# A change to a kernel

A Trainium2 kernel in raw Bass. Each change is traced through the code before it is run; then its result is given, and at the end why.

## The inputs

From the reference program:

~~~python
D_MODEL = 1024
BATCH = 1
SEQ = 512
DEPTH = 1
MEM_TOKENS = 256
N_MEM_HEADS = 4
DH_MEM = 128
MEM_WIDTH = N_MEM_HEADS * DH_MEM
N_DIFF_HEADS = 8
DH_DIFF = 64
DIFF_Q_WIDTH = N_DIFF_HEADS * 2 * DH_DIFF
DIFF_V_WIDTH = N_DIFF_HEADS * 2 * DH_DIFF
Q_BLOCK = 128
POOL_WINDOWS = (2, 4, 8, 16)
POOL_GROUPS = len(POOL_WINDOWS)
POOL_GROUP_WIDTH = 128
POOL_WIDTH = POOL_GROUPS * POOL_GROUP_WIDTH
N_BRANCHES = 3
IN_COLS = 2 * DIFF_Q_WIDTH + DIFF_V_WIDTH + POOL_WIDTH + MEM_WIDTH + N_BRANCHES * D_MODEL
D_FF = 2816
CONV_WIDTH = 3
NORM_EPS = 1e-6
DEPTH_2 = 2
GRID_W = 64
CTX_LEN = 256
HEAD_DIM = 64
ROPE_THETA = 10000.0
EPS = 1e-6
NEG_INF = -1e30
ATTN_SCALE = HEAD_DIM ** -0.5
A_HEADS = 8
A_KV_HEADS = 2
B_HEADS = 8
B_KV_HEADS = 2
B_WINDOW = 128
C_WIDTH = 512
C_CONV = 31
D_HEADS = 8
NA_KH = 8
NA_KW = 16
A_Q = A_HEADS * HEAD_DIM
A_KV = A_KV_HEADS * HEAD_DIM
B_Q = B_HEADS * HEAD_DIM
B_KV = B_KV_HEADS * HEAD_DIM
D_W = D_HEADS * HEAD_DIM
EVEN_IN = sum(EVEN_WIDTHS)
def setup_inputs(seed=0):
    out = dict(first_inputs(seed))
    for name, value in second_inputs(seed + 1).items():
        if name != "x":
            out[name + "_2"] = value
    return out
def setup_inputs(seed=0):
    import zlib
    import numpy as np
    out = dict(_drawn_inputs(seed))
    spreads = {}
    factors = {'lambda_k1': 3.181,
     'lambda_q2': 3.335,
     'norm_mem': 8.0,
     'conv_b': 3.311,
     'ctx_2': 5.928,
     'mod_b_2': 8.0,
     'norm_g_2': 8.0,
     'a_q_gain_2': 8.0,
     'a_k_gain_2': 8.0,
     'b_sink_2': 8.0,
     'c_dw_b_2': 42.828,
     'c_ln_g_2': 22.424,
     'c_ln_b_2': 57.481,
     'd_rpb_2': 8.0}
    for name, (base, spread) in spreads.items():
        noise = np.random.default_rng([zlib.crc32(name.encode()), seed]).standard_normal(out[name].shape)
        drawn = base * np.exp(spread * noise) if base else spread * noise
        out[name] = __import__('jax').numpy.asarray(drawn.astype(out[name].dtype))
    for name, factor in factors.items():
        out[name] = (out[name] * factor).astype(out[name].dtype)
    return out
~~~

## The kernel

This version passes the check below. Parts that the changes do not touch are left out, as marked.

~~~python
import math
from contextlib import contextmanager
import numpy as np
import concourse.bass as bass
from concourse import mybir
from concourse.alu_op_type import AluOpType as ALU
F32 = mybir.dt.float32
F32R = mybir.dt.float32r
ACT = mybir.ActivationFunctionType
AX = mybir.AxisListType.X
P = 128
EPS = 1e-6
D_MODEL, SEQ, MEM, CTX = 1024, 512, 256, 256
DT = D_MODEL // P
NB = SEQ // P
CB = CTX // P
ALL = CTX + SEQ
DIFF_HEADS, DIFF_DH = 8, 64
MEM_HEADS = 4
# ... lines 20 to 22 left out
D_FF, FT = 2816, 2816 // P
# ... lines 24 to 26 left out
CT = 512 // P
MASKED = -1e30
LARGE = 3e38
MOD_COLS = 256
# ... lines 31 to 36 left out
    at, places = 0, {}
    for name, n in ROWS.items():
        places[name] = at
# ... lines 40 to 76 left out
    q_col, k_col, _, used = near_columns()
# ... lines 78 to 96 left out
        self.at = {e: n + 1 for n, e in enumerate(self.events)}
# ... lines 98 to 101 left out
    def by(self, *event):
        event = event if len(event) > 1 else event[0]
        assert self.n < len(self.events) and self.events[self.n] == event, (self.name, event, self.events[self.n:self.n + 2])
        self.n += 1
        return self.sem, 1
ONE = lambda n: [1] * n
GATED_POOL = [1, 1, 2] * 4
JOBS = [("up_", ONE(4)), ("q", ONE(8)), ("k", ONE(8)), ("v", [0, 4] * 4), ("pg", GATED_POOL), ("qm", ONE(4)), ("km", ONE(4)),
        ("vm", [0, 2] * 2), ("agt", ONE(16)), ("mg", GATED_POOL), ("wo", ONE(8)), ("up", ONE(44)), ("dn", ONE(24)),
        ("qA", ONE(4)), ("kA", ONE(1)), ("vA", ONE(1)), ("kB", ONE(1)), ("qB", ONE(4)),
        ("vB", ONE(1)), ("ag", ONE(4)), ("bg", ONE(4)), ("wo2", ONE(8)),
        ("u0", ONE(4)), ("u1", ONE(4)), ("dq", ONE(4)), ("dk", ONE(4)), ("dv", [0, 6] * 2), ("dg", ONE(4)), ("cg", ONE(4)),
        ("wo3", ONE(8))]
# ... lines 115 to 123 stand in the diff
    return [(name, i) for i in range(start, n)]
def taken(table):
    return [(job, u) for job, pattern in table.items() for u, c in enumerate(pattern) if c != "-"]
def build(nc, a):
    PE, ACTE, DVE, POOL, SP = nc.tensor, nc.scalar, nc.vector, nc.gpsimd, nc.sync
    base = [(nc.sbuf_base + 63) // 64 * 64]
    def sb(name, shape, dt=F32):
        size = 4 * int(np.prod(shape[1:]))
        at = base[0]
        base[0] += (size + 63) // 64 * 64
        return nc.alloc_sbuf_tensor_at(name, shape, dt, offset=at)
# ... lines 135 to 137 left out
    xT = sb("x_T", [P, DT, SEQ])
    hhi, hlo = sb("h_hi", [P, DT, SEQ], F32R), sb("h_lo", [P, DT, SEQ], F32R)
    C0 = base[0]
    chi, clo = sb("c_hi", [P, DT, CTX], F32R), sb("c_lo", [P, DT, CTX], F32R)
    places, n_groups = row_places()
    cols = sb("cols", [P, n_groups * P])
# ... lines 144 to 150 stand in the diff
    modT = sb("mod_T", [P, 2, 24, 2])
    R0 = base[0]
    R_END = nc.sbuf_usable_end
    def region(at):
        pos = [at]
        def put(name, shape, dt=F32):
            size = 4 * int(np.prod(shape[1:]))
            t = nc.alloc_sbuf_tensor_at(name, shape, dt, offset=pos[0])
            pos[0] += (size + 63) // 64 * 64
            put.end = pos[0]
            assert put.end <= R_END, (name, put.end, R_END)
            return t
        return put
    ps = nc.alloc_psum_tensor("ps", [P, 8 * 512], F32)
    def bank(b, n=512, off=0, parts=P):
        return ps[0:parts, b * 512 + off:b * 512 + off + n]
# ... lines 167 to 169 left out
    def f(ap):
        return ap.bitcast(F32)
    eps = small[:, 0:1]
# ... lines 173 to 178 left out
    zero1 = small[:, 20:21]
    slopes = small[:, 24:32]
    sm = small[:, 48:80]
    hs, hrms = small[:, 96:128], small[:, 128:160]
    gsc = small[:, 160:192].rearrange("p (n t) -> p n t", n=4)
# ... lines 184 to 187 left out
    put = region(R0)
# ... lines 189 to 196 left out
    put = region(R0 + 16384)
    ahi, alo = put("a_hi", [P, DT, SEQ], F32R), put("a_lo", [P, DT, SEQ], F32R)
    yT = region(R0)("y_T", [P, DT, SEQ])
    put = region(F0)
    mhi, mlo = put("m_hi", [P, DT, MEM], F32R), put("m_lo", [P, DT, MEM], F32R)
    xin2 = region(F0)("x_again", [P, NB, D_MODEL])
    put = region(G0)
# ... lines 204 to 208 left out
    put = region(G0)
# ... lines 210 to 212 left out
    put = region(G0)
    kmT = put("km_T", [P, MEM_HEADS, MEM])
    vm = put("vm", [P, CB, MEM_HEADS * P])
    mod_sums = [[region(H0)("mod_sums0", [P, 2, MOD_COLS]), region(F0)("mod_sums0_odd", [P, 2, MOD_COLS])],
                [nc.alloc_sbuf_tensor_at("mod_sums1", [P, 2, MOD_COLS], F32, offset=C0 - 2048),
                 region(R0 + 90112)("mod_sums1_odd", [P, 2, MOD_COLS])]]
    min_ = region(H0 + 2048)("mem_in", [P, CB, D_MODEL])
    om = region(H0 + 2048)("om", [P, NB, MEM_HEADS * P])
    put = region(C0)
    xjunk = [put(f"x_squares{n}", [P, D_MODEL]) for n in range(4)]
    mod_raw = [nc.alloc_sbuf_tensor_at(f"mod_raw{p}", [P, DT * MOD_COLS], F32, offset=C0 + p * 8192) for p in range(2)]
    put = region(C0)
    sc2 = [put(f"diff_s{n}", [P, 2, SEQ]) for n in range(3)]
    aT = [put(f"diff_aT{n}", [P, SEQ]) for n in range(2)]
    put = region(C0)
# ... lines 228 to 231 left out
    put = region(R0)
    fhi, flo = put("f_hi", [P, FT, SEQ], F32R), put("f_lo", [P, FT, SEQ], F32R)
    put = region(C0)
    cbuf = [put(f"conv{n}", [P, SEQ]) for n in range(4)]
    gel = [put(f"gel{n}", [P, SEQ]) for n in range(2)]
    up_scale = put("up_scale", [P, SEQ])
# ... lines 238 to 243 stand in the diff
    kk_ = {x_: put(f"k_{x_}", [P, ALL]) for x_ in "AB"}
    kx_ = {x_: put(f"k_crossed_{x_}", [P, ALL]) for x_ in "AB"}
    v3 = {x_: put(f"v_{x_}", [P, ALL // P, P]) for x_ in "AB"}
    WORK2 = put.end
# ... lines 248 to 250 left out
    put = region(WORK2)
# ... lines 252 to 261 left out
    put = region(GATED_AT)
# ... lines 263 to 267 left out
    put = region(O0)
# ... lines 269 to 276 left out
    put = region(C0)
# ... lines 278 to 280 left out
    put = region(oend)
# ... lines 282 to 284 left out
    put = region(R0)
    dbias += [put(f"bias{n}", [P, W2]) for n in range(2, 4)]
    assert put.end <= O0
    put = region(O0 + 4 * CT * (SEQ + 2 * PADC + 2 + SEQ + SEQ))
    ohi, olo = put("o_hi", [P, DT, SEQ], F32R), put("o_lo", [P, DT, SEQ], F32R)
    put = region(C0)
    sg = [put(f"sg{n}", [P, SEQ]) for n in range(2)]
    pg = [put(f"pg{n}", [P, SEQ]) for n in range(2)]
# ... lines 293 to 299 stand in the diff
        wdiag[n] = put(f"diag_{n}", [P, width])
        wsq[n] = [put(f"square_{n}{i}", [P, width]) for i in range(2)]
# ... lines 302 to 304 left out
    for n, at in SUM_AT.items():
        put = region(at)
# ... lines 307 to 313 stand in the diff
    signals = []
    def signal(name, events):
        signals.append(Signal(nc, name, events))
        return signals[-1]
    first_chunk, n_chunks, chunk_last, round_after, n_tiles = {}, 0, [], {}, {}
    for job, ends in JOBS:
        first_chunk[job], u = n_chunks, 0
# ... lines 321 to 342 left out
    ctx_landed = nc.alloc_semaphore("ctx_landed")
# ... lines 344 to 353 left out
    chunk_lo = signal("chunk_lo", range(n_chunks))
    tile_done = signal("tile_done", [e for job, _ in JOBS for e in each(job, n_tiles[job])])
    freed_act = signal("freed_act", taken(BY_ACT))
    freed_dve = signal("freed_dve", taken(BY_DVE))
# ... lines 358 to 364 left out
    fm_turned = signal("fm_turned", each("c", DT))
    fm_act = signal("fm_act", each("c", DT))
    lam_summed = signal("lam_summed", ["sum", "row", "cols"])
    lam_exp = signal("lam_exp", [0])
    lam_spread = signal("lam_spread", [0])
# ... lines 370 to 390 stand in the diff
    maxed = signal("maxed", units)
# ... lines 392 to 423 left out
    product = signal("product", mods)
    mod_set = signal("mod_set", mods)
# ... lines 426 to 446 left out
    ffn_lo = signal("ffn_lo", range(FT))
# ... lines 448 to 483 left out
    def in_ring(name, tiles, emptied, banks=(0, 1, 2, 3)):
        for u in range(tiles):
            b = banks[u % len(banks)]
            BANK[name, u], BEFORE[name, u] = b, holder.get(b)
            EMPTIED[name, u] = emptied(u)
            holder[b] = (name, u)
# ... lines 490 to 502 left out
    in_ring("om", 4, lambda u: [ts_lo("om", u)], (2, 3))
    in_ring("mg", 16, by_table("mg"), TWO)
    in_ring("wo", 8, by_table("wo"))
# ... lines 506 to 512 stand in the diff
    in_ring("kB", 1, lambda u: [kv_taken("B", 0)], (0,))
    in_ring("qB", 4, by_table("qB"), (1, 0))
    in_ring("vB", 1, lambda u: [kv_taken("B", 1)], (6,))
    in_ring("wo2", 8, by_table("wo2"), (0, 1, 2))
    for name, n in (("u0", 4), ("u1", 4), ("dq", 4), ("dk", 4), ("dv", 12), ("cg", 4), ("wo3", 8)):
        in_ring(name, n, by_table(name), dict(dk=TWO, dv=(1, 3), cg=(1, 2, 3, 0)).get(name, (0, 1, 2, 3)))
    def ring_bank(name, u):
        return BANK[name, u]
    def wait_bank(name, u):
        if BEFORE[name, u]:
            for s in EMPTIED[BEFORE[name, u]]:
                PE.wait_ge(*s)
    def act_step(ins):
        ins.then_inc(act_chain, 1)
        chained["act"] += 1
    def act_after():
        ACTE.wait_ge(act_chain, chained["act"])
    def dve_step(ins):
        ins.then_inc(dve_chain, 1)
        chained["dve"] += 1
# ... lines 533 to 539 stand in the diff
    w_in, ev, od = a["w_in"][0], a["ev_w_in_2"][0], a["od_w_in_2"][0]
    D = D_MODEL
    def at_cols(w, start, end, width=P, r0=0, r1=D_MODEL):
        return [(w[r0:r1, c:c + width], (r1 - r0) // P, width) for c in range(start, end, width)]
    FF = D_FF
    SOURCES = dict(
        qm=at_cols(w_in, 3584, 4096), up_=at_cols(w_in, 3072, 3584), km=at_cols(a["w_mem_kv"][0], 0, 512),
        vm=at_cols(a["w_mem_kv"][0], 512, 1024), q=at_cols(w_in, 0, 1024), k=at_cols(w_in, 1024, 2048),
        v=at_cols(w_in, 2048, 3072), wo=at_cols(a["w_out"][0], 0, 1024),
        agt=[c for j in range(0, 1024, 256)
             for c in at_cols(w_in, 4096 + j, 4352 + j) + at_cols(a["w_attn_branch"][0], j, j + 256)],
        mg=[c for j in range(0, 1024, 256)
            for c in at_cols(w_in, 6144 + j, 6400 + j) + at_cols(a["w_mem_branch"][0], j, j + 256, 256, 0, 512)],
        pg=[c for j in range(0, 1024, 256)
            for c in at_cols(w_in, 5120 + j, 5376 + j) + at_cols(a["w_pool_branch"][0], j, j + 256, 256, 0, 512)],
        up=[c for i in range(FF // 256) for h in (0, FF) for c in at_cols(a["w_up"][0], h + 256 * i, h + 256 * i + 256)],
        dn=[c for t in range(8) for k in range(3)
            for c in at_cols(a["w_down"][0], P * t, P * t + P, P, 8 * k * P, min(8 * k + 8, FT) * P)],
        qA=at_cols(ev, 0, 512), qB=at_cols(ev, 1280, 1792), kA=at_cols(ev, 512, 640), vA=at_cols(ev, 640, 768), kB=at_cols(ev, 1792, 1920), vB=at_cols(ev, 1920, 2048),
        ag=at_cols(ev, 768, 1280), bg=at_cols(ev, 2048, 2560), wo2=at_cols(a["ev_w_out_2"][0], 0, 1024),
        u0=at_cols(od, 0, 256) + at_cols(od, 512, 768), u1=at_cols(od, 256, 512) + at_cols(od, 768, 1024),
        dq=at_cols(od, 1536, 2048), dk=at_cols(od, 2048, 2560), dv=at_cols(od, 2560, 3072), dg=at_cols(od, 3072, 3584),
        cg=at_cols(od, 1024, 1536), wo3=at_cols(a["od_w_out_2"][0], 0, 1024))
    CHUNKS = [c for job, _ in JOBS for c in SOURCES[job]]
    assert len(CHUNKS) == n_chunks
    def sp_chunk(c):
        src, kt, n = CHUNKS[c]
# ... lines 567 to 579 left out
        src = a["mod_w_2"][layer][:, m * MOD_COLS:(m + 1) * MOD_COLS]
        SP.dma_start(mod_raw[m % 2][:].rearrange("p (k n) -> p k n", k=DT),
                     src.rearrange("(k p) n -> p k n", p=P)).then_inc(mod_landed[m % 2], 16)
    def act_round(c):
        if c >= n_chunks:
            return
        p, n = c % PLACES, CHUNKS[c][1] * CHUNKS[c][2]
        ACTE.wait_ge(chunk_landed[p], 16 * (c // PLACES + 1))
        if c >= PLACES:
            ACTE.wait_ge(*tile_done(*chunk_last[c - PLACES]))
        ACTE.activation(whi[:, p, 0:n], raw[:, p, 0:n], ACT.Copy).then_inc(*chunk_hi.by(c))
    def pool_windows():
# ... lines 592 to 601 left out
        for g, w in enumerate(POOL_WINDOWS):
# ... lines 603 to 615 left out
            POOL.wait_ge(pool_step, steps[0])
            POOL.tensor_tensor(upT[:, g, POOL_PAD:], cur[:, POOL_PAD:], upT[:, g, POOL_PAD:],
                               ALU.subtract).then_inc(*windows.by(g))
            POOL.wait_ge(*windows(g))
            yield
    def pool_squares():
        total = wdiag["h2"][:]
        for t in range(1, DT):
            POOL.wait_ge(*squared("h2", t))
# ... lines 625 to 635 stand in the diff
            if c >= first_chunk["q"] + 4:
                next(means, None)
# ... lines 638 to 641 left out
    def chunk_views(c):
        _, kt, n = CHUNKS[c]
        return [t[:, c % PLACES, 0:kt * n].rearrange("p (k n) -> p k n", k=kt) for t in (whi, wlo)]
# ... lines 645 to 647 left out
    def mm3(out, whi_, wlo_, xhi_, xlo_, first, last, flip=False):
        for n, (w, x) in enumerate(((wlo_, xhi_), (whi_, xlo_), (whi_, xhi_))):
            l, r = (x, w) if flip else (w, x)
            ins = PE.matmul(out, l, r, start=first and n == 0, stop=last and n == 2)
        return ins
    def pe_idle(n, operand, b):
        for _ in range(n):
            PE.matmul(bank(b), operand[:, 0:P], operand[:, 0:SEQ])
    def pe_tile(job, u, xs, hi, lo, kt, ready=None, order=None):
        b = ring_bank(job, u)
        wait_bank(job, u)
        for n, (xh, xl, tok_) in enumerate(xs):
# ... lines 660 to 670 left out
    def pe_gemm(job, xs, ready=None, after_tile=None, first=0, order=None):
# ... lines 672 to 719 left out
    def dve_take(job, evict, long=lambda u: False):
        for u in range(n_tiles[job]):
            if long(u):
                yield
            evict(u)
            yield
# ... lines 726 to 738 left out
    def act_copy(job, u, dst, src, scale=1.0):
        ACTE.wait_ge(*tile_done(job, u))
        ACTE.activation(dst, src, ACT.Copy, scale=scale).then_inc(*freed_act.by(job, u))
    def dve_copy(job, u, dst, src, scale=None):
# ... lines 743 to 747 left out
    def run(steps):
        for _ in steps:
            pass
    X = [(hhi, hlo, SEQ)]
    M = [(mhi, mlo, MEM)]
    C = [(chi, clo, CTX)]
    XC = X + C
    TOKENS = dict(vm=[(mhi, mlo, b) for b in range(CB)], v=[(hhi, hlo, b) for b in range(NB)],
                  dv=[(chi, clo, b) for b in range(CB)] + [(hhi, hlo, b) for b in range(NB)])
    T_COPIED = dict(qm=(qmT, SEQ, 0, P ** -0.5), up_=(upT, SEQ, POOL_PAD, None), km=(kmT, MEM, 0, None))
    def act_copied(job):
        dst, n, at, scale = T_COPIED[job]
# ... lines 760 to 764 left out
        dst, n, at, scale = T_COPIED[job]
# ... lines 766 to 769 left out
    def act_tokens(job, dst, every=False):
# ... lines 771 to 775 left out
    def dve_tokens(job, dst):
        def evict(u):
            p, n = divmod(u, len(TOKENS[job]))
# ... lines 779 to 794 stand in the diff
            wait_bank(name, t)
            for k in range(NB):
                ins = PE.transpose(bank(ring_bank(name, t), P, k * P), block(t, k), ident[:])
            ins.then_inc(*ts_turned.by(name, t))
    def act_token_to_split(name, hi, n, gain=None):
        for t in range(n):
            ACTE.wait_ge(*ts_turned(name, t))
            if gain is None:
                ACTE.activation(hi[:, t, :], bank(ring_bank(name, t)), ACT.Copy).then_inc(*ts_hi.by(name, t))
            else:
                ACTE.activation(hi[:, t, :], bank(ring_bank(name, t)), ACT.Identity, scale=gain,
                                bias=zero1).then_inc(*ts_hi.by(name, t))
    def dve_token_to_split(name, hi, lo, n, gain=None):
        for t in range(n):
            DVE.wait_ge(*ts_hi(name, t))
            if gain is None:
                DVE.tensor_tensor(lo[:, t, :], bank(ring_bank(name, t)), f(hi[:, t, :]),
                                  ALU.subtract).then_inc(*ts_lo.by(name, t))
            else:
                DVE.scalar_tensor_tensor(lo[:, t, :], bank(ring_bank(name, t)), gain, f(hi[:, t, :]),
                                         ALU.mult, ALU.subtract).then_inc(*ts_lo.by(name, t))
    def act_squares(name, src, ready):
        for t in range(DT):
            ready(t)
# ... lines 819 to 826 stand in the diff
                                start=t == 0 and b == 0, stop=t == DT - 1, skip_group_check=True)
            ins.then_inc(*sqsum.by(name, t))
    def act_squares_summed(name, src):
        ACTE.activation(wdiag[name][:], src[:, 0, :], ACT.Square).then_inc(*squared.by(name, 0))
        for t in range(1, DT):
            if t >= 3:
                ACTE.wait_ge(*summed(name, t - 2))
            ACTE.activation(wsq[name][t % 2][:], src[:, t, :], ACT.Square).then_inc(*squared.by(name, t))
    def dve_squares_summed(name):
        for t in range(1, DT):
            DVE.wait_ge(*squared(name, t))
            if t >= 2:
                DVE.wait_ge(*summed(name, t - 1))
            DVE.tensor_tensor(wdiag[name][:], wdiag[name][:], wsq[name][t % 2][:],
                              ALU.add).then_inc(*summed.by(name, t))
    def sum_bank(name):
        return 4 if name == "c1" else 7
    def pe_sum_of_sum(name, sum_, last):
        PE.wait_ge(*last)
        nb = tokens(name) // P
        for b in range(nb):
            ins = PE.matmul(bank(sum_bank(name), 1, b), sum_[:, b * P:(b + 1) * P], ones[:, 0:1], start=b == 0, stop=True,
                            skip_group_check=True)
        ins.then_inc(*sqsum.by(name, DT - 1))
    def act_rms(name, preload=True, then=ACT.Exp):
        nb = tokens(name) // P
        if preload:
            ACTE.preload_act_table(ACT.Sqrt)
        ACTE.wait_ge(*sqsum(name, DT - 1))
        ACTE.activation(statistics(name)[0][:, 0:nb], bank(sum_bank(name), nb), ACT.Sqrt, scale=1.0 / D_MODEL,
                        bias=eps).then_inc(*rms.by(name))
        if then:
            ACTE.preload_act_table(then)
    def dve_rstd(name):
        nb = tokens(name) // P
        DVE.wait_ge(*rms(name))
        DVE.reciprocal(statistics(name)[1][:, 0:nb], statistics(name)[0][:, 0:nb]).then_inc(*rstd.by(name))
    def dve_diag(name):
        nb = tokens(name) // P
        DVE.wait_ge(*rstd(name))
        for b in range(nb):
            ins = DVE.scalar_tensor_tensor(wdiag[name][:, b * P:(b + 1) * P], ident[:], statistics(name)[1][:, b:b + 1],
                                           ones[:], ALU.mult, ALU.mult)
        ins.then_inc(*diag.by(name))
    def pe_spread(name, b):
        PE.wait_ge(*diag(name))
        PE.matmul(bank(b, tokens(name)), ones[:], wdiag[name][:]).then_inc(*spread.by(name))
    def strips(ap):
        return ap.rearrange("p (c r) -> p c r", r=8)
    def grid(ap):
# ... lines 877 to 886 stand in the diff
            else:
                ACTE.activation(to(hi[:, t, 0:n]), of(wtmp[name][t % 3][:]), ACT.Identity,
                                bias=shift_of(t)).then_inc(*n_hi.by(name, t))
    def dve_apply(name, src, hi, lo, b, gain_of, shift_of=None):
# ... lines 891 to 983 left out
        rms_, _ = statistics(name)
# ... lines 985 to 990 left out
        rms_, rstd_ = statistics(name)
# ... lines 992 to 1067 left out
        DVE.tensor_scalar(nsink, bank(4, 8, 1), -1.0, None, ALU.mult).then_inc(*lam_summed.by("cols"))
    def pe_first_projections():
        pe_x()
        up_ = pe_gemm("up_", X, ready=lambda n, k: PE.wait_ge(*n_lo("h", k)))
        for _ in range(4):
# ... lines 1073 to 1086 left out
        up_ = act_copied("up_")
        for _ in range(4):
# ... lines 1089 to 1097 left out
        up_ = dve_copied("up_")
        for _ in range(4):
# ... lines 1100 to 1111 left out
    def pe_attention(x_, us, probs, probsT, before=lambda s: None):
# ... lines 1113 to 1153 left out
    def dve_attention(x_, us, probsT, scale=1.0, before=lambda s: None):
# ... lines 1155 to 1202 left out
    def act_attention(x_, us, probs, probsT, scale=1.0, before=lambda s: None):
# ... lines 1204 to 1234 left out
    def dve_weigh(layer, m):
        DVE.wait_ge(mod_landed[m % 2], 16 * (layer * MOD_CHUNKS // 2 + m // 2 + 1))
        if m >= len(mod_sums[layer]):
            DVE.wait_ge(*product(layer, m - len(mod_sums[layer])))
        w = mod_raw[m % 2][:].rearrange("p (k n) -> p k n", k=DT)
        at = chained["dve"]
        for k in range(DT):
            for n in range(2):
                out, c = mod_sum(layer, m)[:, n, :], cond[:, k, n:n + 1]
                if k == 0:
                    dve_step(DVE.scalar_tensor_tensor(out, w[:, k, :], c, zero1.to_broadcast([P, MOD_COLS]), ALU.mult, ALU.add))
                else:
                    DVE.wait_ge(dve_chain, at + 2 * k + n - 1)
                    ins = DVE.scalar_tensor_tensor(out, w[:, k, :], c, out, ALU.mult, ALU.add)
                    if (k, n) == (DT - 1, 1):
                        ins.then_inc(*weighed.by(layer, m))
                    else:
                        dve_step(ins)
    def mod_bank(layer, m):
        return (7, 3)[m % 2] if layer == 1 and m >= MOD_LATE else 4 + m % 2
    def pe_product(layer, m):
        PE.wait_ge(*weighed(layer, m))
        if m >= 2:
            PE.wait_ge(*mod_set(layer, m - 2))
        for o in range(2):
            for n in range(2):
                ins = PE.matmul(bank(mod_bank(layer, m), 1, 2 * o + n), mod_sum(layer, m)[:, n, o * P:(o + 1) * P], ones[:, 0:1])
        ins.then_inc(*product.by(layer, m))
    def dve_mod_set(layer, m):
        DVE.wait_ge(*product(layer, m))
        for o in range(2):
            t = layer * 3 * DT + 2 * m + o
            ins = DVE.tensor_scalar(mod_flat[:, t, :], bank(mod_bank(layer, m), 2, 2 * o), col("mod_b_2", t), None, ALU.add)
        ins.then_inc(*mod_set.by(layer, m))
# ... lines 1269 to 1366 left out
    def act_gated_branch(job, after=lambda u: None, before_branch=lambda: None):
# ... lines 1368 to 1381 left out
    def dve_gated_branch(job, after=lambda u: None, before_branch=lambda: None):
# ... lines 1383 to 1429 left out
        ACTE.wait_ge(*tile_done("pg", 15))
# ... lines 1431 to 1439 left out
            DVE.tensor_scalar(mdiag[:, b, :], ident[:], statistics("mem")[1][:, b:b + 1], None,
                              ALU.mult).then_inc(*diag.by("mem", b))
        for t in range(DT):
            DVE.wait_ge(*n_hi("mem", t))
            DVE.scalar_tensor_tensor(mlo[:, t, :], bank(ring_bank("mem", t), MEM), col("norm_mem", t), f(mhi[:, t, :]),
                                     ALU.mult, ALU.subtract).then_inc(*n_lo.by("mem", t))
# ... lines 1446 to 1491 left out
        at = pe_gated_branch("agt", [(ahi, alo, SEQ)], DT, lambda: pe_token_to_split(
            "ao", lambda t, k: qT[:, t, k * P:(k + 1) * P], DT, lambda t: head_scaled(t)),
            lambda n, k: PE.wait_ge(*ts_lo("ao", k)))
        for _ in range(5):
# ... lines 1496 to 1502 left out
        ACTE.activation(hrms, hs, ACT.Sqrt, scale=1.0 / P, bias=eps).then_inc(*head_rms.by(0))
# ... lines 1504 to 1604 left out
    UP_FIRST = 3
    def pe_up_first():
        views = [chunk_views(first_chunk["up"] + u) for u in range(UP_FIRST)]
        for k in range(DT):
            if k + 3 < DT:
                pe_x_back(k + 3)
            PE.wait_ge(*n_lo("h2", k))
            for u, (hi, lo) in enumerate(views):
                if k == 0:
                    PE.wait_ge(*chunk_lo(first_chunk["up"] + u))
                    wait_bank("up", u)
# ... lines 1616 to 1621 stand in the diff
        up = pe_gemm("up", X, first=UP_FIRST)
        next(up)
        pe_spread("h2", 5)
        run(up)
        for c in range(24):
            u, kk = divmod(c, 3)
            PE.wait_ge(*chunk_lo(first_chunk["dn"] + c))
            hi, lo = chunk_views(first_chunk["dn"] + c)
            if kk == 0:
                wait_bank("dn", u)
            for k in range(min(8, FT - 8 * kk)):
                kf = 8 * kk + k
                if u == 0:
# ... lines 1635 to 1646 stand in the diff
            t = 2 * i + u % 2 + (FT if u >= 2 else 0)
            w, j = cbuf[u][:], 2 * i + u - 2
# ... lines 1649 to 1651 left out
            if i >= 1 and u >= 2:
                ACTE.wait_ge(*ffn_lo(j - 2))
            ACTE.activation(w, bank(ring_bank("up", n)), ACT.Identity, scale=col("conv_w", t + 4 * FT),
                            bias=col("conv_b", t)).then_inc(*ffn_id.by(n))
            if n:
                finish(n - 1)
        def finish(n):
# ... lines 1659 to 1665 left out
            else:
                ACTE.wait_ge(*ffn_prod(j))
                ACTE.activation(fhi[:, j, :], w, ACT.Copy).then_inc(*ffn_hi.by(j))
        run(act_take("up", evict))
        finish(2 * FT - 1)
        ACTE.preload_act_table(ACT.Sqrt)
        ACTE.dma_start(cin[:], a["ctx_2"][0].rearrange("(b p) d -> p b d", p=P)).then_inc(ctx_landed, 16)
# ... lines 1673 to 1678 stand in the diff
            ACTE.wait_ge(*tile_done("dn", c))
            ACTE.activation(ydn[:, u, :], b, ACT.Copy)
            if u >= 2:
                ACTE.wait_ge(*summed("down", u - 2))
# ... lines 1683 to 1688 stand in the diff
            t = 2 * i + u % 2 + (FT if u >= 2 else 0)
            w, j = cbuf[u], 2 * i + u - 2
            b = bank(ring_bank("up", n))
            DVE.wait_ge(*tile_done("up", n))
# ... lines 1693 to 1710 left out
        def remainder(n):
            i, u = divmod(n, 4)
            w, j = cbuf[u], 2 * i + u - 2
            if u >= 2:
                DVE.wait_ge(*ffn_hi(j))
                DVE.tensor_tensor(flo[:, j, :], w[:], f(fhi[:, j, :]), ALU.subtract).then_inc(*ffn_lo.by(j))
        run(dve_take("up", evict))
        gate(2 * FT - 1)
# ... lines 1719 to 1734 stand in the diff
    def shift(layer, cond_):
        return lambda t: modT[:, layer, t, cond_:cond_ + 1]
    def modulated_gain(layer, cond_):
        return lambda t: gsc[:, 2 * layer + cond_, t:t + 1]
# ... lines 1739 to 1764 left out
    def act_keys_values(x_, u):
        job = "kv"[u] + x_
        dst, b = (vT_ if u else kk_)[x_], ring_bank(job, 0)
# ... lines 1768 to 1771 left out
        ACTE.activation(dst[:, 0:CTX], bank(7 if job == "vB" else 4 + b, CTX), ACT.Copy).then_inc(*kv_taken.by(x_, u))
        act_round(first_chunk[job] + 3)
    def act_values(x_, b):
        ACTE.wait_ge(*v_turned(x_))
        for n in range(2):
            first, last = 4 * n, min(4 * n + 4, ALL // P)
            ins = ACTE.activation(v3[x_][:, first:last, :], bank(b + n, (last - first) * P).rearrange("p (k n) -> p k n", n=P),
# ... lines 1779 to 1808 stand in the diff
            PE.matmul(bank(6, 512, 0, 10), gat[:, n, :], w[:, 0:512], start=n == 0, stop=n == 4)
# ... lines 1810 to 1849 left out
        next(pairs_)
        next(at)
# ... lines 1852 to 1870 stand in the diff
        for dst, src in ((gat[:], a["t_head_gather"].rearrange("p (n c) -> p n c", n=5)),
                         (spr[:], a["t_head_spread"].rearrange("p (n c) -> p n c", n=5)), (cosT[:], a["t_rope_cos"]),
                         (sinT[:], a["t_rope_sin"]), (rotm[:], a["t_rotate"])):
# ... lines 1874 to 1880 stand in the diff
        ACTE.wait_ge(*kv_taken("A", 0))
        ACTE.wait_ge(*q_gathered(0))
        ACTE.activation(sq_tile[0][:], kk_["A"][:], ACT.Square).then_inc(*q_squared.by(4))
# ... lines 1884 to 1886 left out
        ACTE.activation(rms10[0:10, :], ps[0:10, 6 * 512:6 * 512 + ALL], ACT.Sqrt, bias=eps[0:10],
                        scale=1.0).then_inc(*head_rms10.by(0))
# ... lines 1889 to 1897 left out
    def act_cross_keys(x_):
# ... lines 1899 to 1923 stand in the diff
        at = dve_take("qB", lambda u: dve_copy("qB", u, qT3["B"][:, u, 0:CTX], bank(4 + ring_bank("qB", u), CTX),
# ... lines 1925 to 2486 left out
        def ready(n, k):
            PE.wait_ge(*(g_lo("cg", k) if k < 4 else g_lo("dg", k - 4)))
# ... lines 2489 to 2554 left out
        SP.wait_ge(out_stored, 16 * NB)
    def sync_program():
# ... lines 2557 to 2563 stand in the diff
            if c in mod_at:
                sp_mod(*mod_at[c])
            if c == first_chunk["wo"] + 4:
                SP.wait_ge(*tile_done("mg", 15))
# ... lines 2568 to 2638 left out
~~~

## The check

Each version is built for the chip and then run in the instruction-level simulator with its race detector on. The run must end, and the outputs must be finite and agree with the reference within bounds. A version can fail by a data race, a semaphore race, a deadlock, NaN or inf, wrong values, a read of memory that it has not written, or a refusal by the build. The simulator fills memory that was never written with NaN and refuses most reads of bytes that still belong to an earlier tile.

## Change 1, to the kernel above

~~~diff
--- before.py
+++ after.py
@@ -115,9 +115,8 @@
 BY_ACT = dict(up_="-A-A", q="A" * 8, k="A" * 8, v="A" * 16, pg="AA--" * 4, qm="-A-A", km="-A-A", vm="-A-A", agt="AA--" * 4,
               mg="AA--" * 4, wo="A" * 8, dn="A" * 8, qA="AAAA", qB="AAAA", u0="--AA", u1="--AA", dq="AAAA", dk="AAAA",
               dv="A" * 12)
-BY_DVE = dict(up_="D-D-", pg="--DD" * 4, qm="D-D-", km="D-D-", vm="D-D-", agt="--DD" * 4, mg="--DD" * 4, qA="DDDD",
-              qB="DDDD", wo2="D" * 8, u0="DD--", u1="DD--", cg="DDDD", wo3="D" * 8)
-NORMS = ("h", "mem", "mix", "h2", "ffn", "hx0", "c0", "hx1", "c1", "final")
+BY_DVE = dict(up_="D-D-", pg="--DD" * 4, qm="D-D-", km="D-D-", vm="D-D-", agt="--DD" * 4, mg="--DD" * 4, qB="DDDD", wo2="D" * 8, u0="DD--", u1="DD--", cg="DDDD", wo3="D" * 8)
+NORMS = ("h", "mem", "mix", "h2", "ffn", "hx0", "hx1", "c1", "final")
 MOD_CHUNKS = 3 * D_MODEL // MOD_COLS
 MOD_LATE = 2 * D_MODEL // MOD_COLS
 def each(name, n, start=0):
@@ -144,7 +143,7 @@
     ident = sb("ident", [P, P])
     ones = sb("ones", [P, P])
     small = sb("small", [P, 256])
-    stat = sb("statistics", [P, len(NORMS) + 1, 8])
+    stat = sb("statistics", [P, len(NORMS) + 2, 8])
     rowvec = sb("rowvec", [1, 16])
     djunk = nc.alloc_sbuf_tensor_at("diff_squares", [P, 2, P], F32, offset=base[0])
     lamrow = sb("lamrow", [1, 4, DIFF_DH])
@@ -238,6 +237,7 @@
     ydn = nc.alloc_sbuf_tensor_at("y_down", [P, DT, SEQ], F32, offset=C0 - 2 * 16384)
     cin = nc.alloc_sbuf_tensor_at("ctx_in", [P, CB, D_MODEL], F32, offset=C0 - 16384)
     cT = nc.alloc_sbuf_tensor_at("ctx_T", [P, DT, CTX], F32, offset=R0)
+    cin2 = nc.alloc_sbuf_tensor_at("ctx_again", [P, CB, D_MODEL], F32, offset=R0 + 71680)
     put = region(R0 + 4 * DT * CTX)
     qT3 = {x_: put(f"q_{x_}", [P, 4, ALL]) for x_ in "AB"}
     GATED_AT = put.end
@@ -293,7 +293,7 @@
     put = region(O0)
     sqc = [put(f"lsq{n}", [P, SEQ]) for n in range(CT)]
     tok = region(O0)("out_tok", [P, NB, D_MODEL])
-    WORK_AT = dict(h2=R0 + 20480, hx0=WORK2, c0=WORK2 + 12288, hx1=R0 + 14336, c1=R0 + 49152)
+    WORK_AT = dict(h2=R0 + 20480, hx0=WORK2, hx1=R0 + 14336, c1=R0 + 49152)
     wdiag, wsq, wtmp = {}, {}, {}
     for n, at in WORK_AT.items():
         put, width = region(at), CTX if n in ("c0", "c1") else SEQ
@@ -307,7 +307,7 @@
         acc[n] = put(f"sum_{n}", [P, SEQ])
         asq[n] = [put(f"sum_square_{n}{i}", [P, SEQ]) for i in range(2)]
     for n in ("mix", "ffn"):
-        put = region(C0)
+        put = region(C0 if n == "mix" else GATED_AT)
         wdiag[n] = put(f"diag_{n}", [P, SEQ])
         wtmp[n] = [put(f"scaled_{n}{i}", [P, SEQ]) for i in range(2)]
     wdiag["hx1"], wdiag["final"] = acc["layer"], acc["final"]
@@ -370,21 +370,31 @@
     cols_turned = signal("cols_turned", range(n_groups))
     cols_set = signal("cols_set", range(n_groups))
     cond_turned = signal("cond_turned", [0])
-    squared = signal("squared", [e for n in ("h2", "hx0", "c0", "layer", "c1", "final") for e in each(n, DT)])
-    summed = signal("summed", [(n, t) for n in ("mix", "down", "c0", "layer", "c1", "final")
-                               for t in range(n in ("c0", "c1"), DT)])
+    squared = signal("squared", [e for n in ("h2", "hx0", "layer", "c1", "final") for e in each(n, DT)])
+    summed = signal("summed", [(n, t) for n in ("mix", "down", "layer", "c1", "final")
+                               for t in range(n == "c1", DT)])
     h2_summed = signal("h2_summed", range(1, DT))
     cleared = signal("cleared", ["mix", "down", "layer", "final"])
     sqsum = signal("sqsum", [(n, t) for n in NORMS[2:] for t in (range(DT) if n == "hx0" else (DT - 1,))])
     by_block = each("h", NB) + each("mem", CB)
-    rms = signal("rms", by_block + list(NORMS[2:]))
-    rstd = signal("rstd", by_block + list(NORMS[2:]))
+    by_rows = by_block + ["mix", "h2"] + each("c0", CB) + list(NORMS[4:])
+    rms = signal("rms", by_rows)
+    rstd = signal("rstd", by_rows)
     diag = signal("diag", by_block + list(NORMS[2:-1]))
     spread = signal("spread", NORMS[2:-1])
-    applied = ("h2", "hx0", "c0", "hx1", "c1")
+    applied = ("h2", "hx0", "hx1", "c1")
     n_scaled = signal("n_scaled", [e for n in applied[1:] for e in each(n, DT)])
     n_hi = signal("n_hi", [e for n in ("h", "mem") + applied for e in each(n, DT)])
     n_lo = signal("n_lo", [e for n in ("h", "mem") + applied for e in each(n, DT)])
+    c_scaled = signal("c_scaled", range(DT))
+    c_turned = signal("c_turned", range(DT))
+    c_hi = signal("c_hi", range(DT))
+    c_lo = signal("c_lo", range(DT))
+    rows_normed = signal("rows_normed", range(CB))
+    gains_set = signal("gains_set", range(2))
+    qa_ctx = signal("qa_ctx", range(4))
+    qa_ctx_taken = signal("qa_ctx_taken", range(4))
+    again_ctx_landed = nc.alloc_semaphore("ctx_again_landed")
     x_added = signal("x_added", each("mix", DT) + each("ffn", DT))
     units = [("mem", s) for s in range(16)]
     scored = signal("scored", units)
@@ -506,7 +516,6 @@
     in_ring("x", 8, lambda u: [x_added("mix", u)], (4, 5, 3))
     in_ring("up", 44, lambda u: [ffn_tap(u)])
     in_ring("dn", 8, by_table("dn"))
-    in_ring("c", 8, lambda u: [fm_act("c", u)])
     in_ring("qA", 4, by_table("qA"))
     in_ring("kA", 1, lambda u: [kv_taken("A", 0)], (0,))
     in_ring("vA", 1, lambda u: [kv_taken("A", 1)], (1,))
@@ -533,7 +542,7 @@
     def dve_after():
         DVE.wait_ge(dve_chain, chained["dve"])
     def statistics(name):
-        i = (NORMS + ("ln",)).index(name)
+        i = (NORMS + ("ln", "c0")).index(name)
         return stat[:, i, 0:4], stat[:, i, 4:8]
     def tokens(name):
         return CTX if name in ("mem", "c0", "c1") else SEQ
@@ -625,11 +634,16 @@
             if t >= 2:
                 POOL.wait_ge(*h2_summed(t - 1))
             POOL.tensor_tensor(total, total, wsq["h2"][t % 2][:], ALU.add).then_inc(*h2_summed.by(t))
+    def pool_c(t):
+        POOL.wait_ge(*c_hi(t))
+        POOL.tensor_tensor(clo[:, t, :], c_work(t), f(chi[:, t, :]), ALU.subtract).then_inc(*c_lo.by(t))
     def gpsimd_program():
         means = pool_windows()
         for c in range(n_chunks):
             if c == first_chunk["up"] + 4:
                 pool_squares()
+            for t in C_CHUNKS.get(c - first_chunk["dn"] - 3, ()):
+                pool_c(t)
             p, n = c % PLACES, CHUNKS[c][1] * CHUNKS[c][2]
             POOL.wait_ge(*chunk_hi(c))
             POOL.tensor_tensor(wlo[:, p, 0:n], raw[:, p, 0:n], f(whi[:, p, 0:n]), ALU.subtract).then_inc(*chunk_lo.by(c))
@@ -779,16 +793,17 @@
             if n % 2 == 0:
                 dve_copy(job, u, dst[:, n, p * 256:(p + 1) * 256], bank(ring_bank(job, u), 256))
         return dve_take(job, evict)
-    def pe_feature_major(name, src, nb, waits):
-        for t in range(DT):
-            waits(t)
-            b = t % 4
-            for k in range(nb):
-                ins = PE.transpose(bank(b, P, k * P), src[:, k, t * P:(t + 1) * P], ident[:])
-            ins.then_inc(*fm_turned.by(name, t))
-    def act_feature_major(name, dst, nb, t):
-        ACTE.wait_ge(*fm_turned(name, t))
-        ACTE.activation(dst[:, t, :], bank(t % 4, nb * P), ACT.Copy).then_inc(*fm_act.by(name, t))
+    def ctx_back_bank(t):
+        return (6, 4)[t // 2 % 2], t % 2 * CTX
+    def pe_ctx_back(t):
+        b, at = ctx_back_bank(t)
+        for k in range(CB):
+            ins = PE.transpose(bank(b, P, at + k * P), cin2[:, k, t * P:(t + 1) * P], ident[:])
+        ins.then_inc(*fm_turned.by("c", t))
+    def act_ctx_back(t):
+        b, at = ctx_back_bank(t)
+        ACTE.wait_ge(*fm_turned("c", t // 2 * 2 + 1))
+        ACTE.activation(cT[:, t, :], bank(b, CTX, at), ACT.Copy).then_inc(*fm_act.by("c", t))
     def pe_token_to_split(name, block, n, first):
         for t in range(n):
             PE.wait_ge(*first(t))
@@ -819,8 +834,10 @@
             if t >= 2:
                 ACTE.wait_ge(*sqsum(name, t - 2))
             ACTE.activation(wsq[name][t % 2][:], src[:, t, :], ACT.Square).then_inc(*squared.by(name, t))
-    def pe_sum_squares(name):
+    def pe_sum_squares(name, between={}):
         for t in range(DT):
+            if t in between:
+                between[t]()
             PE.wait_ge(*squared(name, t))
             for b in range(NB):
                 ins = PE.matmul(bank(7, 1, b), wsq[name][t % 2][:, b * P:(b + 1) * P], ones[:, 0:1],
@@ -877,10 +894,11 @@
         return ap.rearrange("p (r c) -> p c r", r=8)
     def orders(name):
         return (strips, grid) if name == "hx1" else (lambda ap: ap, lambda ap: ap)
-    def act_apply(name, hi, shift_of=None):
+    def act_apply(name, hi, shift_of=None, beside=lambda t: None):
         n = tokens(name)
         to, of = orders(name)
         for t in range(DT):
+            beside(t)
             ACTE.wait_ge(*n_scaled(name, t))
             if shift_of is None:
                 ACTE.activation(hi[:, t, 0:n], wtmp[name][t % 3][:], ACT.Copy).then_inc(*n_hi.by(name, t))
@@ -1616,6 +1634,8 @@
                 ins = mm3(bank(ring_bank("up", u)), hi[:, k], lo[:, k], hhi[:, k, :], hlo[:, k, :], k == 0, k == DT - 1)
                 if k == DT - 1:
                     ins.then_inc(*tile_done.by("up", u))
+    C_TURNS = {(20, 1): 0, (20, 3): 1, (20, 5): 2, (21, 1): 3, (21, 3): 4, (21, 5): 5, (22, 1): 6, (22, 3): 7}
+    C_CHUNKS = {20: (0, 1, 2), 21: (3, 4, 5), 22: (6, 7)}
     def pe_ffn():
         pe_up_first()
         pe_sum_of_sum("h2", wdiag["h2"], h2_summed(DT - 1))
@@ -1635,12 +1655,42 @@
                     PE.wait_ge(*ffn_lo(kf))
                 ins = mm3(bank(ring_bank("dn", u)), hi[:, k, :], lo[:, k, :], fhi[:, kf, :], flo[:, kf, :], kf == 0,
                           kf == FT - 1)
+                if (c, k) in C_TURNS:
+                    pe_c_turn(C_TURNS[c, k])
             ins.then_inc(*tile_done.by("dn", c))
-            if kk == 0 and u:
-                pe_product(1, u - 1)
-        pe_product(1, MOD_LATE - 1)
+            if c % 2 and 3 <= c < 3 + 2 * MOD_LATE:
+                pe_product(1, (c - 3) // 2)
+        run(pe_qa_ctx(0))
         pe_sum_of_sum("ffn", acc["down"], summed("down", DT - 1))
+        at = pe_qa_ctx(1)
+        for _ in range(DT // 2):
+            next(at)
         pe_spread("ffn", 6)
+        run(at)
+        run(pe_qa_ctx(2))
+    def pe_c_turn(t):
+        if t < 2:
+            PE.wait_ge(*rows_normed(CB - 1))
+        else:
+            PE.wait_ge(*c_scaled(t - 2))
+        for k in range(CB):
+            ins = PE.transpose(bank(6 + t % 2, P, k * P), cin[:, k, t * P:(t + 1) * P], ident[:])
+        ins.then_inc(*c_turned.by(t))
+    def pe_qa_ctx(u):
+        c = first_chunk["qA"] + u
+        PE.wait_ge(*chunk_lo(c))
+        hi, lo = chunk_views(c)
+        if u == 0:
+            PE.wait_ge(*mod_set(1, MOD_LATE - 1))
+        if u >= 2:
+            PE.wait_ge(*qa_ctx_taken(u - 2))
+        for k in range(DT):
+            if u == 0:
+                PE.wait_ge(*c_lo(k))
+            ins = mm3(bank(4 + u % 2, CTX), hi[:, k, :], lo[:, k, :], chi[:, k, :], clo[:, k, :], k == 0, k == DT - 1)
+            if k == DT - 1:
+                ins.then_inc(*qa_ctx.by(u))
+            yield
     def act_ffn():
         def evict(n):
             i, u = divmod(n, 4)
@@ -1673,6 +1723,12 @@
         ACTE.wait_ge(*cleared("down"))
         def evict_down(c):
             u, kk = divmod(c, 3)
+            if c == 13:
+                act_c_rms()
+            if c == 17:
+                act_c_rows()
+            for t in C_CHUNKS.get(c, ()):
+                act_c(t)
             if kk < 2:
                 return
             b = bank(ring_bank("dn", u))
@@ -1683,6 +1739,35 @@
             ACTE.activation(asq["down"][u % 2][:], b, ACT.Square).then_inc(*freed_act.by("dn", u))
         run(act_take("dn", evict_down))
         act_rms("ffn", False, None)
+        ACTE.wait_ge(*tile_done("dn", 23))
+        ACTE.dma_start(cin2[:], a["ctx_2"][0].rearrange("(b p) d -> p b d", p=P)).then_inc(again_ctx_landed, 16)
+        act_round(first_chunk["qA"] + 3)
+    def act_c_rms():
+        rms_, _ = statistics("c0")
+        ACTE.wait_ge(ctx_landed, 16)
+        for b in range(CB):
+            act_step(ACTE.activation(ps[:, 6 * 512:8 * 512], cin[:, b, :], ACT.Square, accum_out=hs[:, 16 + b:17 + b]))
+            act_after()
+            ACTE.activation(rms_[:, b:b + 1], hs[:, 16 + b:17 + b], ACT.Sqrt, scale=1.0 / D_MODEL,
+                            bias=eps).then_inc(*rms.by("c0", b))
+    def act_c_rows():
+        for b in range(CB):
+            ACTE.wait_ge(*rstd("c0", b))
+            ACTE.activation(cin[:, b, :], cin[:, b, :], ACT.Identity, scale=statistics("c0")[1][:, b:b + 1],
+                            bias=zero1).then_inc(*rows_normed.by(b))
+    def c_work(t):
+        return mod_sums[1][t // 2 % 2][:, t % 2, :]
+    def act_c(t):
+        if t == 0:
+            ACTE.wait_ge(*product(1, MOD_LATE - 1))
+            ACTE.wait_ge(*gains_set(0))
+        if t >= 4:
+            ACTE.wait_ge(*c_lo(t - 4))
+        ACTE.wait_ge(*c_turned(t))
+        ACTE.activation(c_work(t), bank(6 + t % 2, CTX), ACT.Identity, scale=modulated_gain(0, 1)(t),
+                        bias=shift(0, 1)(t)).then_inc(*c_scaled.by(t))
+        ACTE.wait_ge(*c_scaled(t))
+        ACTE.activation(chi[:, t, :], c_work(t), ACT.Copy).then_inc(*c_hi.by(t))
     def dve_ffn():
         def evict(n):
             i, u = divmod(n, 4)
@@ -1719,16 +1804,21 @@
         remainder(2 * FT - 1)
         DVE.wait_ge(*tile_done("up", 43))
         dve_clear("down")
+        dve_gains(0)
         for c in range(24):
             u, kk = divmod(c, 3)
-            if kk == 0:
-                dve_weigh(1, u)
-                if u:
-                    dve_mod_set(1, u - 1)
+            if c % 2 == 0 and 4 <= c < 4 + 2 * MOD_LATE:
+                dve_mod_set(1, c // 2 - 2)
+            if c % 2 == 0 and c < 2 * MOD_LATE:
+                dve_weigh(1, c // 2)
+            if c == 15:
+                for b in range(CB):
+                    DVE.wait_ge(*rms("c0", b))
+                    DVE.reciprocal(statistics("c0")[1][:, b:b + 1],
+                                   statistics("c0")[0][:, b:b + 1]).then_inc(*rstd.by("c0", b))
             if kk == 2:
                 DVE.wait_ge(*freed_act("dn", u))
                 dve_add_square("down", u)
-        dve_mod_set(1, MOD_LATE - 1)
         dve_rstd("ffn")
         dve_diag("ffn")
         dve_add_normed("ffn", ydn, "norm_ffn_post")
@@ -1779,30 +1869,47 @@
                                   ACT.Copy)
         ins.then_inc(*v_taken.by(x_))
     def pe_even_projections():
-        def ctx_bank(t):
-            if t == 0:
-                PE.wait_ge(ctx_landed, 16)
-            wait_bank("c", t)
-        pe_feature_major("c", cin, CB, ctx_bank)
-        pe_sum_squares("hx0")
+        at = pe_qa_ctx(3)
+        views = [chunk_views(first_chunk["qA"] + u) for u in range(4)]
+        for t in range(DT):
+            PE.wait_ge(*squared("hx0", t))
+            for b in range(NB):
+                ins = PE.matmul(bank(7, 1, b), wsq["hx0"][t % 2][:, b * P:(b + 1) * P], ones[:, 0:1],
+                                start=t == 0 and b == 0, stop=t == DT - 1, skip_group_check=True)
+            ins.then_inc(*sqsum.by("hx0", t))
+            if t < 4:
+                next(at)
+                next(at)
+        PE.wait_ge(again_ctx_landed, 16)
+        PE.wait_ge(*x_added("ffn", DT - 1))
+        pe_ctx_back(0)
+        pe_ctx_back(1)
+        PE.wait_ge(*qa_ctx_taken(2))
+        pe_ctx_back(2)
+        pe_ctx_back(3)
+        for u in range(4):
+            wait_bank("qA", u)
+        pe_idle(8, views[3][0].rearrange("p k n -> p (k n)"), 0)
+        PE.wait_ge(*qa_ctx_taken(3))
         pe_spread("hx0", 5)
-        for n, (xh, xl, tok_) in enumerate(XC):
-            if n == 1:
-                pe_sum_of_sum("c0", wdiag["c0"], summed("c0", DT - 1))
-                pe_spread("c0", 6)
+        pe_idle(6, views[3][0].rearrange("p k n -> p (k n)"), 0)
+        def qa_step(u, k):
+            hi, lo = views[u]
+            ins = mm3(bank(ring_bank("qA", u)), hi[:, k, :], lo[:, k, :], hhi[:, k, :], hlo[:, k, :], k == 0, k == DT - 1)
+            if k == DT - 1:
+                ins.then_inc(*tile_done.by("qA", u))
+        for k in range(DT // 2):
+            PE.wait_ge(*n_lo("hx0", k))
             for u in range(4):
-                c = first_chunk["qA"] + u
-                PE.wait_ge(*chunk_lo(c))
-                hi, lo = chunk_views(c)
-                if n == 0:
-                    wait_bank("qA", u)
-                for k in range(DT):
-                    if u == 0:
-                        PE.wait_ge(*n_lo(("hx0", "c0")[n], k))
-                    ins = mm3(bank(ring_bank("qA", u) + 4 * n, tok_), hi[:, k, :], lo[:, k, :], xh[:, k, 0:tok_],
-                              xl[:, k, 0:tok_], k == 0, k == DT - 1)
-                if n == 1:
-                    ins.then_inc(*tile_done.by("qA", u))
+                qa_step(u, k)
+        for u in range(4):
+            if u < 2:
+                PE.wait_ge(*fm_act("c", 2 * u + 1))
+                pe_ctx_back(2 * u + 4)
+                pe_ctx_back(2 * u + 5)
+            for k in range(DT // 2, DT):
+                PE.wait_ge(*n_lo("hx0", k))
+                qa_step(u, k)
         def gather(n):
             w = sq_tile[n % 4]
             PE.wait_ge(*q_squared(n))
@@ -1852,19 +1959,20 @@
         return pairs_
     KEYS_FIRST = (4, 0, 1, 2, 3)
     def act_even_projections():
-        for t in range(DT):
-            if t == 0:
-                ACTE.wait_ge(*ffn_lo(FT - 1))
-            act_feature_major("c", cT, CB, t)
-        act_round(first_chunk["qA"] + 3)
-        act_squares("hx0", xT, lambda t: ACTE.wait_ge(*x_added("ffn", t)))
+        def take_ctx(u):
+            ACTE.wait_ge(*qa_ctx(u))
+            ACTE.activation(qT3["A"][:, u, 0:CTX], bank(4 + u % 2, CTX), ACT.Copy).then_inc(*qa_ctx_taken.by(u))
+        def ready(t):
+            ACTE.wait_ge(*x_added("ffn", t))
+            if t in (3, 6):
+                take_ctx(t // 3 + 1)
+        take_ctx(0)
+        take_ctx(1)
+        act_squares("hx0", xT, ready)
         act_rms("hx0", False)
-        act_apply("hx0", hhi, shift(0, 0))
-        ACTE.wait_ge(*fm_act("c", DT - 1))
-        act_squares_summed("c0", cT)
-        act_rms("c0")
-        act_apply("c0", chi, shift(0, 1))
+        act_apply("hx0", hhi, shift(0, 0), lambda t: act_ctx_back(t - 4) if t >= 4 else None)
         def evict_a(u):
+            act_ctx_back(u + 4)
             ACTE.wait_ge(*tile_done("qA", u))
             ACTE.activation(qT3["A"][:, u, CTX:], bank(ring_bank("qA", u)), ACT.Copy).then_inc(*freed_act.by("qA", u))
         run(act_take("qA", evict_a))
@@ -1874,7 +1982,6 @@
             ACTE.dma_start(dst, src).then_inc(rope_landed, 16)
         ACTE.dma_start(band[:], a["t_band"]).then_inc(band_landed, 16)
         ACTE.wait_ge(*freed_act("qA", 3))
-        ACTE.wait_ge(*freed_dve("qA", 3))
         for n in range(4):
             ACTE.activation(sq_tile[n][:], A_tiles[n], ACT.Square).then_inc(*q_squared.by(n))
         act_keys_values("A", 0)
@@ -1899,25 +2006,19 @@
         ACTE.wait_ge(*roped(x_, 4))
         ACTE.activation(kx_[x_][HEAD:2 * HEAD, :], kk_[x_][0:HEAD, :], ACT.Copy)
         ACTE.activation(kx_[x_][0:HEAD, :], kk_[x_][HEAD:2 * HEAD, :], ACT.Copy).then_inc(*keys_crossed.by(x_))
+    def dve_gains(layer):
+        DVE.wait_ge(*mod_set(layer, (MOD_CHUNKS, MOD_LATE)[layer] - 1))
+        for cn in range(2):
+            g0 = places["norm_g_2"] + layer * DT
+            ins = DVE.scalar_tensor_tensor(gsc[:, 2 * layer + cn, :], modT[:, layer, DT:2 * DT, cn], 1.0,
+                                           cols[:, g0:g0 + DT], ALU.add, ALU.mult)
+        ins.then_inc(*gains_set.by(layer))
     def dve_even_projections():
-        DVE.wait_ge(*mod_set(1, MOD_LATE - 1))
-        for layer in range(2):
-            for cn in range(2):
-                g0 = places["norm_g_2"] + layer * DT
-                dve_step(DVE.scalar_tensor_tensor(gsc[:, 2 * layer + cn, :], modT[:, layer, DT:2 * DT, cn], 1.0,
-                                                  cols[:, g0:g0 + DT], ALU.add, ALU.mult))
+        dve_gains(1)
         dve_rstd("hx0")
-        dve_after()
+        DVE.wait_ge(*gains_set(1))
         dve_diag("hx0")
         dve_apply("hx0", xT, hhi, hlo, 5, modulated_gain(0, 0), shift(0, 0))
-        dve_squares_summed("c0")
-        dve_rstd("c0")
-        dve_diag("c0")
-        dve_apply("c0", cT, chi, clo, 6, modulated_gain(0, 1), shift(0, 1))
-        def evict_a(u):
-            DVE.wait_ge(*tile_done("qA", u))
-            DVE.tensor_copy(qT3["A"][:, u, 0:CTX], bank(4 + ring_bank("qA", u), CTX)).then_inc(*freed_dve.by("qA", u))
-        run(dve_take("qA", evict_a))
         DVE.wait_ge(*head_rms10(0))
         DVE.reciprocal(inv10[0:10, :], rms10[0:10, :]).then_inc(*head_inv10.by(0))
         DVE.wait_ge(rope_landed, 5 * 16)
@@ -2557,7 +2658,7 @@
         sp_start()
         sp_inputs()
         mod_at = {first_chunk["q"] + 2 * m: (0, m) for m in range(MOD_CHUNKS)}
-        mod_at.update({first_chunk["dn"] + max(3 * m + 2, 4): (1, m) for m in range(MOD_LATE)})
+        mod_at.update({first_chunk["dn"] + max(2 * m + 4, 4 + m): (1, m) for m in range(MOD_LATE)})
         mod_at.update({first_chunk["wo2"] + n: (1, MOD_LATE + m) for m, n in enumerate((4, 5, 8, 9))})
         for c in range(PLACES, n_chunks):
             sp_chunk(c)
~~~

### Trace

1. Hunks in order.
- Tables: qA leaves `BY_DVE`; `c0` leaves `NORMS`.
- `stat` has 9+2 rows, as 10+1 before.
- `cin2` is at R0+71680. The ffn scratch moves from C0 to `GATED_AT`.
- Signals: `c_*`, `rows_normed`, `gains_set`, `qa_ctx*` are added, and `by_rows` puts the two c0 events after h2.
- Ring "c" (banks 0-3) is removed.
- POOL gains `pool_c`.
- Context transposes use banks 6 and 4.
- dn carries context turns (banks 6, 7), and product/weigh/mod_set/SP slots are respaced.
- qA's context half moves to banks 4, 5 before hx0.
- The even projections on PE, ACT and DVE are rewritten.

2. Do signal orders agree? `rms` runs mix, h2, (c0,0), (c0,1), ffn, hx0. ACT emits c0 at c=13 and ffn after dn; DVE emits rstd c0 at c=15. `statistics("c0")` is index 10 of 11 rows. `summed` uses `range(n == "c1", DT)`, which starts at 1 for c1. All match.

3. Modulation pacing. DVE weighs m at c=2m (0..14) and sets m at c=2m+4 (4..18). PE multiplies m after c=2m+3 (3..17). For m=2, weigh at DVE c=4 waits product 0 (PE c=3), which needs weighed 0 (DVE c=0). For m=7, weigh at c=14 waits product 5 (PE c=13). `product(1, 7)` comes at PE c=17 and waits mod_set 5 at DVE c=14. SP loads m beside chunk dn+2m+4, last dn+18. The printed waits contain no cycle; the waits inside `sp_mod` are partly left out.

4. Row statistics. `act_c_rms` writes junk to `ps[:, 6*512:8*512]`, fp32 and legal for ScalarE. Banks 4 and 5 carry products, 0-3 carry dn. The h2 sum in bank 7 was read earlier by ACT. `act_after()` separates the two passes. `act_c_rows` scales `cin` in place after rstd, and the first PE turn waits `rows_normed(CB - 1)`. Ordered.

5. Turns. Triples (20,1),(20,3),(20,5) exist, since c=20 has k 0..5. Turn t uses bank 6+t%2 and waits `c_scaled(t - 2)`. ACT c=20 takes t=0..2, c=21 takes 3..5, c=22 takes 6, 7. `c_work(4)` reuses the row of `c_work(0)` and waits `c_lo(0)`. POOL makes c_lo 0..2 at loop dn+23, before chunk 23; 3..5 at dn+24; 6, 7 at dn+25. For t=7, `c_lo(3)` needs POOL past chunk dn+23, whose hi comes from an ACT round around c=20. The body of `act_take` is left out, but three chunks of lead is consistent with `C_CHUNKS.get(c - first_chunk["dn"] - 3)`.

6. Does chi or clo overwrite live data? chi is C0..C0+8192, exactly mod_raw0; clo is mod_raw1. `act_c(0)` waits `product(1, MOD_LATE - 1)`, so every weighing up to m=7 is over, and clo follows c_hi. `c_work` lies in mod_sums1, part of it in hlo's last 2048 bytes. DVE's hx0 writes to hlo come after ffn rms, whose PE sum follows `run(pe_qa_ctx(0))` with its wait on `c_lo(7)`. Safe.

7. SBUF placements. flo spans R0+45056..90112; `cin2` spans 71680..79872 and its DMA waits `tile_done("dn", 23)`. hx0 scratch starts at R0+51200 (six 2048-byte tiles would end at 63488). qT3 A is 8192..20480, ffn scratch 32768..38912. Rope loads follow `evict_a(3)`, whose `act_ctx_back(7)` waits for all transposes from cin2. No clash.

8. qA context. Bank 4 for u=0 waits mod_set 7, bank 5 for u=1 follows the same wait. u=2 waits taken 0, u=3 waits taken 1. The generator `pe_qa_ctx(3)` gets eight `next` calls at t=0..3, so `qa_ctx(3)` is posted before ACT's t=6 take. hx0's spread in bank 5 waits `qa_ctx_taken(3)`. No deadlock.

9. Context transposes. t=0,1 go to bank 6 after `x_added("ffn", DT - 1)`; t=2,3 to bank 4 after `qa_ctx_taken(2)`; t=4,5 to bank 6 after fm_act 1; t=6,7 to bank 4 after fm_act 3. ACT reads t=4..7 in `evict_a(u)`, as `act_ctx_back(u + 4)`. So bank 4 is read for t=6 in evict_a(2) and t=7 in evict_a(3).

10. Who writes bank 4 next? `act_keys_values` reads `bank(7 if job == "vB" else 4 + b, CTX)`. kA's ring bank is 0, so kA's context product lands in bank 4. What makes PE wait for `fm_act("c", 7)`? `wait_bank("kA", 0)` follows the holder of bank 0, qA tile 0, and waits its emptying event. Formerly both freed_act and freed_dve of ("qA", 0) applied, the second covering the bank-4 context read. Now only `freed_act("qA", 0)` remains, raised in evict_a(0), ahead of the two bank-4 reads. It does not cover them.

11. Does another wait cover it? PE's last fm_act wait is `fm_act("c", 3)` at u=1. `chunk_lo` of kA descends from an ACT round. `act_round(qA + 3)` is issued earlier and `act_keys_values` issues qA+7, leaving qA+4..qA+6 for the four evictions, so kA's round falls after evict_a(0) or (1) on that count. That too precedes the reads. A gather before kA would close it, since `q_squared(0)` follows `freed_act("qA", 3)`. The lines placing kA against the gathers are left out. `q_squared.by(4)` depends on kA through `kv_taken("A", 0)`, so gather(4) must follow kA, while gathers 0..3 may stand either side.

12. Consequence if kA comes directly after qA: PE writes bank 4 while ACT's reads of t=6 and t=7 have no ordering against it. The Trainium skill's PSUM page says the hardware neither arbitrates nor stalls between engines on one bank and quadrant. Long main-token products make overlap in time unlikely, but that is no semaphore order.

13. Remaining places. `pe_idle` writes bank 0 after `wait_bank`, reading a chunk already waited for. `gains_set(1)` replaces `dve_after` before hx0 is applied. kA's bank-0 data and vA's bank 5 are covered by `freed_act` and `n_lo`. None fails.

14. Weighing. Everything printed closes except bank 4 between `act_ctx_back(6)`/`(7)` and kA's context product, where the removed DVE eviction took its wait along. Only an unseen gather or wait ahead of kA would repair the order. The forecast is an unordered PSUM access, with a pass the main alternative.

Verdict before the run: it fails with a data race (chance of passing: 45 in 100).

### Result

The version failed with a data race.

~~~text
PsumBankConflict: PSUM bank conflict (core 0): PE WRITE(ps) and the earlier Activation READ(ps) both use PSUM bank 4, partitions 0-31, and nothing orders them: the earlier instruction is Activation instruction #646 and engine PE is only synchronized with Activation instructions through #639.
Prior Instruction I-12907 : ACT Activation wait:S[fm_turned]>=8 out=[dt.float32@ctx_T_131_set+1792:[[2048, 128], [1, 256]]] in=[dt.float32@ps_set+2304:[[4096, 128], [1, 256]], 0, 1, 0] func=ActivationFunctionType.Copy  update:S[fm_act]++1
Current Instruction I-6887 :  PE Matmult out=[dt.float32@ps_set+2048:[[4096, 128], [1, 256]]] in=[dt.float32r@c_hi_55_set:[[2048, 128], [1, 256]], dt.float32r@w_lo_51_set:[[4096, 128], [1, 128]]] start_tensor_calc=True stop_tensor_calc=False tile_size=(128, 128) tile_position=(0, 0) 
~~~

## Trying a fix

Steps 10 and 11 found this fault. The write to `ps` element 2048 opens bank 4 for kA's context product; the ACT read at 2304 into `ctx_T` element 1792 is `act_ctx_back(7)`, instruction 646, while PE is synchronized through 639. PE must wait for `fm_act("c", 7)` before kA.

~~~diff
--- before.py
+++ after.py
@@ -1911,4 +1911,5 @@
                 PE.wait_ge(*n_lo("hx0", k))
                 qa_step(u, k)
+        PE.wait_ge(*fm_act("c", DT - 1))
         def gather(n):
             w = sq_tile[n % 4]
~~~

The wait follows all qA steps, so it precedes kA and every gather. It covers the last reads of banks 4 and 6. ACT needs only `tile_done("qA", 2)` and the transposes, all issued before it, and its rounds likely need no later PE work, so no cycle is expected. No event count changes. The main risk is a second fault in the left-out code, for instance a later reader that relied on the removed DVE evictions. Chance of passing: 80 in 100.

The patched version passed the check.

The run confirms that the added wait orders bank 4, and the check found no second fault; the patched version was not run on a chip. The patch cures the fault and keeps the change whole. It also holds kA's main-token product in bank 0 behind ACT's last context copies, though only the context product needs the wait; the lines that place kA are left out. That ACT's rounds need no later PE work was a guess at left-out lines, marked likely.

## Why change 1 failed

The deciding rule comes from the message and the Trainium skill's PSUM page: accesses of two engines to one bank and quadrant must be ordered, whichever columns they touch. A wait on the holder of ring bank 0 orders bank 4 only if its event also follows bank 4's last read. Before the change, `freed_dve("qA", 0)` did so for the context read, and the context transposes used banks 0 to 3. The page says the chip does not arbitrate, colliding reads return wrong data and status 1004 results. On a chip the result can therefore be wrong if the two accesses overlap in time (not run).

The trace in hindsight. Steps 10 to 12 decided it and hold. The message confirms the read of t=7; the read of t=6 in `evict_a(2)` is likely exposed too.

Step 11 guessed the rounds inside `act_take` and left open where the gathers stand. The result settles that no wait on `q_squared(0)`, which follows `freed_act("qA", 3)`, came before this product. Steps 3 and 5 also rested partly on left-out bodies. The patched version passed with the one wait added, which agrees with step 13, where no second fault was named.

To carry over. When an eviction is removed from a bank's emptying table and new work borrows its PSUM bank, find the next access to that bank by another engine and check that its wait covers the borrower's last access, not just the ring bank's holder.
